# A change to a kernel

A Trainium2 kernel in raw Bass. Each change is traced through the code before it is run; then its result is given, and at the end why.

## The inputs

From the reference program:

~~~python
D_MODEL = 1024
BATCH = 1
SEQ = 512
DEPTH = 1
SSD_EXPAND = 2
SSD_D_INNER = SSD_EXPAND * D_MODEL
SSD_HEAD_DIM = 64
SSD_N_HEADS = SSD_D_INNER // SSD_HEAD_DIM
SSD_N_GROUPS = 4
SSD_HEADS_PER_GROUP = SSD_N_HEADS // SSD_N_GROUPS
SSD_D_STATE = 128
SSD_CONV_WIDTH = 4
SSD_CHUNK = 128
SSD_CONV_DIM = SSD_D_INNER + 2 * SSD_N_GROUPS * SSD_D_STATE
DT_MIN = 1e-3
DT_MAX = 1e-1
SC_WIDTH = D_MODEL
SC_CONV_WIDTH = 3
N_BRANCHES = 2
D_FF = 2816
FFN_CONV_WIDTH = 3
EPS = 1e-6
IN_SPLIT_SIZES = (SSD_D_INNER, SSD_CONV_DIM, SSD_N_HEADS,
                  SC_WIDTH, SC_WIDTH, SC_WIDTH, N_BRANCHES * D_MODEL)
D_IN_PROJ = sum(IN_SPLIT_SIZES)
HEAD_DIM = 64
MIX_WIDTH = D_MODEL
FOURIER_WIDTH = MIX_WIDTH // 2
ATTN_WIDTH = MIX_WIDTH - FOURIER_WIDTH
N_FOURIER_GROUPS = FOURIER_WIDTH // HEAD_DIM
N_SLOTS = ATTN_WIDTH // HEAD_DIM
DILATED_CONFIGS = ((128, 1), (512, 4), (2048, 16))
N_CFG = len(DILATED_CONFIGS)
N_ATTN_HEADS = N_SLOTS * N_CFG
NORM_EPS = 1e-6
def setup_inputs(seed=0):
    out = dict(first_inputs(seed))
    for name, value in second_inputs(seed + 1).items():
        if name != "x":
            out[name + "_2"] = value
    return out
def setup_inputs(seed=0):
    import zlib
    import numpy as np
    out = dict(_drawn_inputs(seed))
    spreads = {}
    factors = {'mix_post_g': 3.247,
     'ssd_conv_b': 8.0,
     'ssd_d': 4.335,
     'ssd_norm_g': 5.893,
     'ffn_pre_g': 2.853,
     'ffn_post_g': 3.795,
     'ffn_conv_b': 6.899,
     'norm_w_2': 6.819,
     'q_norm_w_2': 8.0,
     'k_norm_w_2': 8.0}
    for name, (base, spread) in spreads.items():
        noise = np.random.default_rng([zlib.crc32(name.encode()), seed]).standard_normal(out[name].shape)
        drawn = base * np.exp(spread * noise) if base else spread * noise
        out[name] = __import__('jax').numpy.asarray(drawn.astype(out[name].dtype))
    for name, factor in factors.items():
        out[name] = (out[name] * factor).astype(out[name].dtype)
    return out
~~~

## The kernel

This version passes the check below. Parts that the changes do not touch are left out, as marked.

~~~python
from contextlib import ExitStack
import numpy as np
import concourse.bass as bass
from concourse import mybir
ALU = mybir.AluOpType
ACT = mybir.ActivationFunctionType
AX = mybir.AxisListType
F32 = mybir.dt.float32
F32R = mybir.dt.float32r
P = 128
S = 512
NT = S // P
# ... lines 13 to 17 left out
SSD_HEADS, HEADS_G, GROUPS, HP, NSTATE = 32, 8, 4, 64, 128
FF_PAIRS = 2816 // P
CFG = 3
# ... lines 21 to 28 left out
N_ATT = 12
# ... lines 30 to 32 left out
R_GRP = 1
R_MIX = R_GRP + GROUPS * 24
R_UP = R_MIX + 3 * DB
R_ATT = R_UP + 2 * FF_PAIRS
E_GRP = 1
E_MIX = E_GRP + GROUPS * 16
E_UP = E_MIX + 3 * DB
E_ATT = E_UP + 2 * FF_PAIRS
E_OUT = E_ATT + 4 * N_ATT
NORM_A, NORM_B = (0, 1, 2, 4), (3, 5, 6, 7)
OUT_TILES = (0, 1, 2, 4, 5, 6, 3)
# ... lines 44 to 47 left out
COL = {}
_at = 0
for _n, _w in _widths:
    COL[_n] = _at
    _at += _w
NCOL = _at
def build(nc, arrays):
    with ExitStack() as ctx:
# ... lines 56 to 77 left out
        def sem(name):
            return ctx.enter_context(nc.semaphore(name))
# ... lines 80 to 82 left out
        tab = keep("tab", [P, NCOL])
# ... lines 84 to 152 left out
        act_hi = g("act_hi", [P, FF_PAIRS, S], F32R)
        act_lo = g("act_lo", [P, FF_PAIRS, S], F32R)
        at_hi = g("at_hi", [P, 2, S], F32R)
        at_lo = at("at_lo", GG_AT, [P, 2, S], F32R)
# ... lines 157 to 163 stand in the diff
        wfb = at("wfb", g.end(), [P, 4, P])
        dhd = at("dhd", g.end() + 2 * KB, [P, 2, P])
        vN = g("vN", [P, CFG, NT, P])
        sga = g("sga", [P, S])
        qk_next = g("qk_next", [P, 2 * CFG, S])
        vN_next = g("vN_next", [P, CFG, NT, P])
# ... lines 170 to 172 left out
        qsq_lo = g("qsq_lo", [P, S], F32R)
        head_r = g("head_r", [P, P], F32R)
        qrt = g("qrt", [P, 3, S])
        vT = g("vT", [P, S])
# ... lines 177 to 187 stand in the diff
        x2_dram = nc.dram_tensor("x2_dram", (P, NT, D), F32, kind="Internal").ap()
        raw_landed = [sem(f"raw_landed{i}") for i in range(4)]
        split_hi = sem("split_hi")
        split_done = sem("split_done")
        units_done = sem("units_done")
        half_done = sem("half_done")
        evacuated = sem("evacuated")
# ... lines 195 to 243 left out
        def norm_sems(k):
            return {n: sem(f"n{k}_{n}") for n in
                    ("product", "squared", "root", "inverse", "scaled", "added", "rows", "rows_act", "turned",
# ... lines 247 to 259 left out
        wf_in = sem("wf_in")
        wf_sums = sem("wf_sums")
        wf_ready = sem("wf_ready")
        bias_scaled = sem("bias_scaled")
# ... lines 264 to 274 stand in the diff
        qk_steps = sem("qk_steps")
        qk_moved = sem("qk_moved")
        v_turned = sem("v_turned")
        v_ready = sem("v_ready")
        v_moved = sem("v_moved")
        gate_moved = sem("gate_moved")
        scored = sem("scored")
        biased = sem("biased")
        exped = sem("exped")
        normed = sem("normed")
        p_turned = sem("p_turned")
        pt_ready = sem("pt_ready")
        attended = sem("attended")
# ... lines 288 to 293 left out
        start_at_one = [*acc_steps, group_root, chunk_steps, state_steps, mod_ready, gate_steps, biased,
                        pt_ready, decays, sc_steps, y_done, mix_steps, attended, ada_steps, units_done,
                        mod_sums, p_turned, ya_steps]
        ident = tab[:, COL["ident"]:COL["ident"] + P]
# ... lines 298 to 315 left out
        def is_first(p):
            return isinstance(p, int) and p == 0
        block = ctx.enter_context(nc.Block())
        @block.sync
        def _(sp):
            for signal in start_at_one:
                sp.sem_inc(signal, 1)
            sp.sem_inc(bias_scaled, NT)
            sp.dma_start(tab[:], arrays["table"]).then_inc(tab_in, 16)
# ... lines 325 to 354 left out
        def _(pool):
            def split(u, raw_slot, slot, landed):
# ... lines 357 to 360 left out
                nc.gpsimd.tensor_tensor(w_lo[:, slot], raw[:, raw_slot], w_hi[:, slot].bitcast(F32),
                                        ALU.subtract).then_inc(split_done, 1)
# ... lines 363 to 376 left out
        def _(pe):
# ... lines 378 to 396 left out
            def tiles(u, slot, bank, x_hi, x_lo, at_, of, ready=False, free=None, start=False, signal=None):
                if ready:
                    pe.wait_ge(split_done, u + 1)
                    pe.wait_ge(*free)
                for m, (t, k) in enumerate(zip(at_, of)):
                    w = slice(t * P, (t + 1) * P)
                    nc.tensor.matmul(ps[:, bank], w_hi[:, slot, w], x_hi[:, k], start=start and m == 0, stop=False)
                    nc.tensor.matmul(ps[:, bank], w_hi[:, slot, w], x_lo[:, k], start=False, stop=False)
                    mm = nc.tensor.matmul(ps[:, bank], w_lo[:, slot, w], x_hi[:, k], start=False,
                                          stop=signal is not None and m == len(of) - 1)
                if signal is not None:
                    mm.then_inc(signal, 1)
            def opening(units, results, x_hi, x_lo, sem_, first, step, free0, free1):
                for k in range(KT + 4):
                    if k < KT:
                        pe.wait_ge(sem_, first + step * k)
                    for n in range(2):
# ... lines 414 to 419 left out
                        bank, slot, w = results[n] % 2, units[n] % 2, slice(t * P, (t + 1) * P)
                        nc.tensor.matmul(ps[:, bank], w_hi[:, slot, w], x_hi[:, t], start=(t == 0), stop=False,
                                         skip_group_check=True)
                        nc.tensor.matmul(ps[:, bank], w_hi[:, slot, w], x_lo[:, t], start=False, stop=False,
                                         skip_group_check=True)
# ... lines 425 to 462 left out
            def group(g, behind):
                def u_(j):
                    return U_GRP + N_GRP * g + j
                def project(j):
                    if j < 2:
                        free = (acc_steps[j], 1 + 4 * g)
                    else:
                        free = (evacuated, E_GRP + 16 * g + j - 1)
# ... lines 471 to 489 left out
                def outputs(c):
# ... lines 491 to 494 left out
                    for h in range(HEADS_G):
                        rows, hc = slice(64 * (h % 2), 64 * (h % 2) + 64), slice(h * HP, (h + 1) * HP)
# ... lines 497 to 537 left out
                for n in range(DB):
                    if n < 2:
                        free = (evacuated, E_GRP + 16 * g + 15 + n)
                    else:
                        free = (acc_steps[n % 2], 1 + 4 * g + n // 2)
                    unit(u_(16 + n // 2), (1 + n // 2) % 2, (R_GRP + 16 + n) % 2, free, y_hi, y_lo,
                         tiles=4, at_k=4 * (n % 2), signal=half_done if n % 2 == 0 else units_done)
# ... lines 545 to 563 left out
            def by_class(u, slot, x_hi, x_lo, first=False, evacuated_before=None):
                pe.wait_ge(split_done, u + 1)
                for r in ((1, 2, 3, 0) if first else range(NT)):
                    if first and r == 0:
                        pe.wait_ge(evacuated, evacuated_before)
                    mm = one_class(r, slot, x_hi, x_lo, first, False)
                mm.then_inc(units_done, 1)
# ... lines 571 to 578 left out
            def last_by_class(u, slots, operands, n):
                pe.wait_ge(split_done, u + 1)
                for m, r in ((0, 0), (0, 1), (0, 2), (1, 0), (1, 1), (0, 3), (1, 2), (1, 3)):
# ... lines 582 to 584 left out
                    if r == NT - 1:
                        mm.then_inc(units_done, 1)
                    elif m == 1:
                        mm.then_inc(n["product"], 1)
            def norm(n, turned):
                pe.wait_ge(n["scaled"], NT)
                for r in range(NT):
                    if r:
                        pe.wait_ge(n["rows"], r)
# ... lines 594 to 637 left out
            def half(p, x):
                j = x // 2
                u = U_ATT + N_ATT * p + j
                if x % 2 == 0:
                    tiles(u, (U_ATT + j) % 2, (R_ATT + j) % 2, h_hi, h_lo, range(0, 4), range(0, 4),
                          ready=True, free=(evacuated, E_ATT + N_ATT * p + j - 1), start=True)
                    return
                tiles(u, (U_ATT + j) % 2, (R_ATT + j) % 2, h_hi, h_lo, range(4, 8), range(4, 8), signal=units_done)
                follow(p, j)
            def follow(p, j):
                if 1 <= j <= 6:
                    m = j - 1
                    pe.wait_ge(qsq_split, 6 * p + m + 1)
                    if m == 0:
                        pe.wait_ge(head_ready, 1)
# ... lines 653 to 659 stand in the diff
                    c = j - 7
                    pe.wait_ge(evacuated, E_ATT + N_ATT * p + 6 + c + 1)
                    if c:
                        pe.wait_ge(v_ready, 3 * p + c)
                    else:
                        pe.wait_ge(qk_root, 6 * p + 6)
                    for t in range(NT):
                        mm = nc.tensor.transpose(ps[:, 7, t * P:(t + 1) * P], vT[:, t * P:(t + 1) * P], ident)
                    mm.then_inc(v_turned, 1)
                if j >= 10:
# ... lines 670 to 672 left out
                    else:
                        pe.wait_ge(v_ready, 3 * p + 3)
                        pe.wait_ge(wf_ready, 2)
                        pe.wait_ge(evacuated, E_ATT + N_ATT * p + 10)
                    for t in range(2 * m, 2 * m + 2):
                        mm = nc.tensor.matmul(ps[:, 7, (t % 2) * 256:(t % 2) * 256 + 256], ufT[:, t * P:(t + 1) * P],
                                              blocks(wf, p), start=True, stop=True)
# ... lines 680 to 718 stand in the diff
            follow(0, 1)
            for x in range(4, 2 * N_ATT):
                half(0, x)
                if x == 7:
# ... lines 723 to 764 stand in the diff
            pe.wait_ge(evacuated, E_OUT + 8)
            slot = U_LAST % 2
            for hv in range(2):
                w = slice(hv * S, (hv + 1) * S)
                for t in range(NT):
                    bank = 4 * hv + t
                    out, q = ps[:, bank], slice(t * P, (t + 1) * P)
                    if bank == 7:
                        pe.wait_ge(out_added, DB)
                    nc.tensor.matmul(out, yo_hi[:, 7, q], w_hi[:, slot, w], start=True, stop=False)
                    nc.tensor.matmul(out, yo_hi[:, 7, q], w_lo[:, slot, w], start=False, stop=False)
                    nc.tensor.matmul(out, yo_lo[:, 7, q], w_hi[:, slot, w], start=False,
                                     stop=True).then_inc(out_sums, 1)
        @block.scalar
        def _(act):
# ... lines 780 to 783 left out
            for t in range(NT):
                if t:
                    act.wait_ge(row_stats, t)
                A(junk[:], x_tok[:, t], ACT.Square, accum_out=small[:, 8 + t:9 + t]).then_inc(row_stats, 1)
            act.wait_ge(row_stats, 4)
            act.wait_ge(setup, 3)
            A(small[:, 12:16], small[:, 8:12], ACT.Sqrt, bias=eps[:, 0:1], scale=1.0 / D).then_inc(row_stats, 1)
            for b in range(DB):
                act.wait_ge(x_turned, b + 1)
                A(xn[:, b], ps[:, 4 + b % 4], ACT.Copy).then_inc(xn_ready, 1)
            act.wait_ge(mod0_ready, 2)
            act.wait_ge(xn_ready, DB)
            for b in range(DB):
                A(h_hi[:, b], xn[:, b], ACT.Identity, bias=mod[:, b:b + 1],
                  scale=coef[:, 0, b:b + 1]).then_inc(h_hi_ready, 1)
            A(dtw[:, 7, 0:SSD_HEADS], col("a_log", 0, SSD_HEADS), ACT.Exp).then_inc(dt_act, 1)
            act.wait_ge(units_done, 1 + 1)
            A(dtr[:, 0], ps[0:SSD_HEADS, 0], ACT.Identity,
              bias=tab[0:SSD_HEADS, COL["dt_bias"]:COL["dt_bias"] + 1]).then_inc(evacuated, 1)
# ... lines 803 to 805 left out
            A(dtw[:, 1], dtw[:, 1], ACT.Exp, scale=-1.0).then_inc(dt_act, 1)
            act.wait_ge(dt_turned, 2)
            A(dtr[:, 1], ps[0:SSD_HEADS, 3], ACT.Copy).then_inc(dt_act, 1)
            act.wait_ge(dt_act, 4)
            act.dma_start(acs_dram, dtr[:, 1]).then_inc(acs_stored, 16)
            with act.Fori(0, GROUPS) as g:
# ... lines 812 to 816 left out
                def out_of(j, unit_no):
                    act.wait_ge(units_done, 1 + U_GRP + N_GRP * g + unit_no + 1)
                def conv_in(j):
# ... lines 820 to 824 left out
                    bank = ps[:, (R_GRP + j) % 2]
# ... lines 826 to 828 left out
                    A(cv[:, j % 2], bank, ACT.Identity, bias=col("conv", (6 * g + j) * 5 + 4),
                      scale=col("conv", (6 * g + j) * 5 + 3)).then_inc(evacuated, 1)
                def conv_silu(j):
# ... lines 832 to 834 left out
                    if j >= 2:
                        act.wait_ge(conv_out, 6 * g + j + 1)
                        A(yg[:, j - 2], xcT[:, j - 2], ACT.Identity,
                          scale=col("d_skip", 4 * g + j - 2)).then_inc(skip_ready, 1)
                def z(b):
                    out_of(6 + b, 6 + b)
                    A(zs[:, b], ps[:, (R_GRP + 6 + b) % 2], ACT.Silu).then_inc(evacuated, 1)
                def chunk(c):
# ... lines 843 to 847 left out
                    for h in range(HEADS_G):
                        ins = A(dec[:, c % 2, h], abc[:, c % 2, h], ACT.Relu,
                                bias=acsN[:, c, bass.ds(HEADS_G * g + h, 1)], scale=-1.0)
# ... lines 851 to 921 left out
            def norm(n, unit_no, then, scale, shift):
# ... lines 923 to 937 left out
                def rows(r):
# ... lines 939 to 950 left out
                def full(b):
# ... lines 952 to 954 left out
                    A(hn[:, b % 4], ps[:, b], ACT.Identity, scale=scale(b), **shift(b)).then_inc(n["full_act"], 1)
                def hi(b):
                    act.wait_ge(n["full_dve" if b % 2 else "full_act"], b // 2 + 1)
                    A(h_hi[:, b], hn[:, b % 4], ACT.Copy).then_inc(n["hi"], 1)
# ... lines 959 to 967 left out
            def up_round(i):
                def tap_in(j):
                    act.wait_ge(units_done, 1 + U_UP + 4 * i + j + 1)
# ... lines 971 to 973 left out
                    A(fcv[:, j], ps[:, (R_UP + j) % 2], ACT.Identity, bias=col("ffn_w", 16 * i + 4 * j + 3),
                      scale=col("ffn_w", 16 * i + 4 * j + 2)).then_inc(evacuated, 1)
# ... lines 976 to 978 left out
                def hi(p):
                    act.wait_ge(ffn_steps, 4 + 4 * i + 2 * p + 1)
                    A(blocks(act_hi, 2 * i + p), af[:, p], ACT.Copy).then_inc(act_hi_ready, 1)
# ... lines 982 to 989 left out
            def stage_hi(k, j):
                act.wait_ge(act_hi_ready, k + 1)
                A(permuted(at_hi[:, j]), natural(blocks(act_hi, k)), ACT.Copy).then_inc(staged_hi, 1)
# ... lines 993 to 998 left out
            with act.Fori(1, FF_PAIRS // 2) as i:
                for j in range(2):
                    act.wait_ge(units_done, 1 + U_DOWN + 2 * i + j - 1)
                    stage_hi(2 * i + j, j)
            def loads():
# ... lines 1004 to 1006 left out
                act.dma_start(dft[:], arrays["dft"]).then_inc(att_in, 16)
                act.dma_start(bias[:], arrays["dist"]).then_inc(att_in, 16)
            norm(n2, U_DOWN + FF_PAIRS - 1, loads, lambda b: col("nw2", b), lambda b: {})
            def take_head_transforms():
                act.wait_ge(wf_sums, 1)
                for m in range(2):
                    A(wf[:, 2 * m:2 * m + 2], ps[:, 2 + m].rearrange("p (b w) -> p b w", b=2),
                      ACT.Copy).then_inc(wf_ready, 1)
            def take(p, j):
                act.wait_ge(units_done, 1 + U_ATT + N_ATT * p + j + 1)
                bank = ps[:, (R_ATT + j) % 2]
                first = is_first(p)
                if j < 6:
# ... lines 1020 to 1023 left out
                    A(qk_next[:, j], bank, ACT.Copy)
                    A(qsq[:], bank, ACT.Square)
                    A(qsq_hi[:], bank, ACT.Square).then_inc(evacuated, 1)
                elif j < 9:
                    if not (first and j == 6):
                        act.wait_ge(v_turned, 3 * p + j - 6)
                    A(vT[:], bank, ACT.Copy).then_inc(evacuated, 1)
                elif j == 9:
                    if not first:
                        act.wait_ge(fv_done, 2 * p)
# ... lines 1034 to 1040 stand in the diff
                        act.wait_ge(gate_moved, p)
                    A(sga_next[:], bank, ACT.Silu).then_inc(evacuated, 1)
                if 1 <= j <= 6:
                    m = j - 1
# ... lines 1045 to 1047 left out
                    A(qrt[:, m % 3], ps[:, 7], ACT.Sqrt, bias=eps[:, 1:2] if m < 3 else eps[:, 0:1],
                      scale=1.0 if m < 3 else 1.0 / HP).then_inc(qk_root, 1)
                if 7 <= j <= 9:
# ... lines 1051 to 1054 left out
                    A(vN_next[:, c], ps[:, 7].rearrange("p (t w) -> p t w", t=NT), ACT.Copy).then_inc(v_ready, 1)
                if j >= 10:
                    m = j - 10
                    act.wait_ge(fv_done, 2 * p + m + 1)
                    if m == 0 and not first:
                        act.wait_ge(ft_done, p)
                    A(fv[:, 2 * m:2 * m + 2], ps[:, 7].rearrange("p (t w) -> p t w", t=2),
                      ACT.Copy).then_inc(fv_ready, 1)
# ... lines 1063 to 1081 stand in the diff
                A(blocks(yo_hi, 4 + a), ya[:], ACT.Copy).then_inc(ya_hi_ready, 1)
            act.wait_ge(n2["lo"], DB)
            A(head_r[:], head_ones, ACT.Copy).then_inc(head_ready, 1)
            for j in range(N_ATT):
                take(0, j)
                if j == 4:
                    take_head_transforms()
            act.wait_ge(x2_stored, 16)
# ... lines 1090 to 1118 stand in the diff
                for t in range(NT):
                    cols = slice(hv * S, (hv + 1) * S)
                    act.wait_ge(out_steps, 4 * hv + t + 1)
                    act.dma_start(out[:, t, cols], x_res[:, t, cols]).then_inc(out_stored, 16)
            act.wait_ge(out_stored, 16 * 8)
        @block.vector
        def _(dve):
            V = nc.vector
            TT, STT, TS = V.tensor_tensor, V.scalar_tensor_tensor, V.tensor_scalar
            V.memset(ones[:], 1.0).then_inc(setup, 1)
            V.memset(eps[:, 0:1], EPS).then_inc(setup, 1)
            V.memset(eps[:, 1:2], HP * EPS).then_inc(setup, 1)
            V.memset(ev[:, :, 0:3], 0.0).then_inc(setup, 1)
            V.memset(scp[:, 0:2], 0.0).then_inc(setup, 1)
            def ada_start(m):
                for k in range(8):
                    n = 8 * m + k
                    dve.wait_ge(ada0_in[k], 16 * (m + 1))
                    if k == 0:
                        TS(acc0[:, m], ada0[:, k], small[:, k:k + 1], None, ALU.mult).then_inc(ada0_steps, 1)
                    else:
                        dve.wait_ge(ada0_steps, n)
                        STT(acc0[:, m], ada0[:, k], small[:, k:k + 1], acc0[:, m], ALU.mult,
                            ALU.add).then_inc(ada0_steps, 1)
# ... lines 1143 to 1145 left out
            V.reciprocal(small[:, 16:20], small[:, 12:16]).then_inc(setup, 1)
            dve.wait_ge(setup, 6)
            for t in range(NT):
                TS(x_tok[:, t], x_tok[:, t], small[:, 16 + t:17 + t], None, ALU.mult).then_inc(row_scaled, 1)
            ada_start(1)
            dve.wait_ge(mod0_sums, 2)
            TT(mod[:, 0:16], ps[:, 2, 0:16], col("ada_b", 0, 16), ALU.add).then_inc(mod0_ready, 1)
            dve.wait_ge(mod0_ready, 1)
            STT(coef[:, 0], mod[:, 8:16], 1.0, col("g_pre", 0, DB), ALU.add, ALU.mult).then_inc(mod0_ready, 1)
            dve.wait_ge(mod0_ready, 2)
            dve.wait_ge(xn_ready, DB)
            for b in range(DB + 1):
                if b < DB:
                    if b >= 2:
                        dve.wait_ge(h_lo_ready, b - 1)
                    TS(hf[:, b % 2], xn[:, b], coef[:, 0, b:b + 1], mod[:, b:b + 1], ALU.mult,
                       ALU.add).then_inc(hf_ready, 1)
                if b:
                    dve.wait_ge(hf_ready, b)
                    dve.wait_ge(h_hi_ready, b)
                    TT(h_lo[:, b - 1], hf[:, (b - 1) % 2], h_hi[:, b - 1].bitcast(F32),
                       ALU.subtract).then_inc(h_lo_ready, 1)
# ... lines 1168 to 1188 left out
            V.tensor_copy(acsN[:].rearrange("p c h -> p (c h)"), ps[:, 5, P:2 * P]).then_inc(dt_tokens, 1)
            dve.wait_ge(dt_tokens, 1)
            dve.wait_ge(acc_cleared, 1)
            with dve.Fori(0, GROUPS) as g:
                def ada_piece(n):
# ... lines 1194 to 1196 left out
                    if k == 0:
                        dve.wait_ge(mod_sums, 1 + g)
                        TS(part, ada_raw[:, hv], w, None, ALU.mult).then_inc(ada_steps, 1)
                    else:
                        dve.wait_ge(ada_steps, 1 + 16 * g + n - 1)
                        STT(part, ada_raw[:, hv], w, part, ALU.mult, ALU.add).then_inc(ada_steps, 1)
                def conv(j):
                    dve.wait_ge(evacuated, E_GRP + 16 * g + j + 1)
# ... lines 1205 to 1321 left out
            with dve.Fori(0, 2) as i:
                for j in range(4):
                    at_ = 16 * i + 4 * j
# ... lines 1325 to 1328 left out
                    TT(mixf[:, j % 2], gts[:, j % 2, 0], gts[:, j % 2, 2], ALU.add).then_inc(mix_steps, 1)
                    dve.wait_ge(mix_hi_ready, 4 * i + j + 1)
                    TT(permuted(blocks(mix_lo, 4 * i + j)), natural(mixf[:, j % 2]),
                       permuted(blocks(mix_hi, 4 * i + j)).bitcast(F32), ALU.subtract).then_inc(mix_steps, 1)
            def norm(n, m, scale, shift):
# ... lines 1334 to 1337 left out
                def rows(r):
                    dve.wait_ge(n["inverse"], NORM_B[r] + 1)
                    TS(br[:, r], xr[:, r], small[:, 28 + r:29 + r], None, ALU.mult).then_inc(n["rows"], 1)
                for r in range(NT):
# ... lines 1342 to 1348 left out
                    TT(xr[:, r], xr[:, r], br[:, r], ALU.add).then_inc(n["added"], 1)
# ... lines 1350 to 1354 left out
                def full(b):
# ... lines 1356 to 1358 left out
                    TS(hn[:, b % 4], ps[:, b], scale(b), shift(b), ALU.mult,
                       *((ALU.add,) if shift(b) is not None else ())).then_inc(n["full_dve"], 1)
                def lo(b):
                    dve.wait_ge(n["hi"], b + 1)
                    TT(h_lo[:, b], hn[:, b % 4], h_hi[:, b].bitcast(F32), ALU.subtract).then_inc(n["lo"], 1)
# ... lines 1364 to 1373 left out
            for j in range(4):
                V.memset(fe[:, j, 0:2], 0.0).then_inc(ffn_taps, 2)
            V.memset(af[:, 0, 0:1], 0.0).then_inc(ffn_steps, 4)
            def up_round(i):
                for p in range(2):
                    for j in (2 * p, 2 * p + 1):
                        dve.wait_ge(evacuated, E_UP + 4 * i + j + 1)
                        for k in range(2):
                            if k:
                                dve.wait_ge(ffn_taps, 8 + 8 * i + 2 * j + 1)
                            STT(fcv[:, j], fe[:, j, k:k + S], col("ffn_w", 16 * i + 4 * j + k), fcv[:, j],
                                ALU.mult, ALU.add).then_inc(ffn_taps, 1)
                    dve.wait_ge(ffn_taps, 8 + 8 * i + 4 * p + 4)
                    dve.wait_ge(ffn_silu, 2 * i + p + 1)
                    TT(af[:, p], fcv[:, 2 * p], fcv[:, 2 * p + 1], ALU.mult).then_inc(ffn_steps, 1)
                    dve.wait_ge(act_hi_ready, 2 * i + p + 1)
                    TT(blocks(act_lo, 2 * i + p), af[:, p], blocks(act_hi, 2 * i + p).bitcast(F32),
                       ALU.subtract).then_inc(ffn_steps, 1)
            def stage_lo(k, j):
                dve.wait_ge(ffn_steps, 4 + 2 * k + 2)
                V.tensor_copy(permuted(at_lo[:, j]), natural(blocks(act_lo, k))).then_inc(staged_lo, 1)
# ... lines 1395 to 1399 left out
            with dve.Fori(1, FF_PAIRS // 2) as i:
                for j in range(2):
                    dve.wait_ge(units_done, 1 + U_DOWN + 2 * i + j - 1)
                    stage_lo(2 * i + j, j)
            norm(n2, 1, lambda b: col("nw2", b), lambda b: None)
            def scale_qk(p, j):
                dve.wait_ge(qk_root, 6 * p + j + 1)
                V.reciprocal(qrt[:, j % 3], qrt[:, j % 3]).then_inc(qk_steps, 1)
                dve.wait_ge(qk_steps, 12 * p + 2 * j + 1)
                STT(qk_next[:, j], qk_next[:, j], col("qk_w", 6 * p + j), qrt[:, j % 3], ALU.mult,
                    ALU.mult).then_inc(qk_steps, 1)
            def split_squares(p, j):
                dve.wait_ge(evacuated, E_ATT + N_ATT * p + j + 1)
                if not (is_first(p) and j == 0):
                    dve.wait_ge(qk_total, 6 * p + j)
                TT(qsq_lo[:], qsq[:], qsq_hi[:].bitcast(F32), ALU.subtract).then_inc(qsq_split, 1)
# ... lines 1416 to 1422 stand in the diff
                V.tensor_copy(sga[:], sga_next[:]).then_inc(gate_moved, 1)
            def split_y(source, gate, y, steps, hi_ready, pair, at_block):
                TT(y[:], source, gate, ALU.mult).then_inc(steps, 1)
                dve.wait_ge(hi_ready, pair + 1)
# ... lines 1427 to 1452 stand in the diff
                    scale_qk(0, j - 1)
            scale_qk(0, 5)
            move_qk(0)
# ... lines 1456 to 1473 stand in the diff
            def add_block(n):
                dve.wait_ge(out_turned, n + 1)
# ... lines 1476 to 1488 stand in the diff
            for m in range(8):
                hv, t = m // 4, m % 4
                dve.wait_ge(out_sums, m + 1)
                x = x_res[:, t, hv * S:(hv + 1) * S]
                TT(x, x, ps[:, m], ALU.add).then_inc(out_steps, 1)
def lay_out(i):
    f = {k: np.ascontiguousarray(np.asarray(v, np.float32)) for k, v in i.items()}
    def blocks_of(w):
        k, n = w.shape
        return w.reshape(k // P, P, n // P, P).transpose(2, 1, 0, 3)
    def column(v):
        return v.reshape(-1, P).T
    zero = np.zeros
    w_in = f["w_in"][0]
    cut = np.cumsum([2048, 3072, SSD_HEADS, D, D, D])
# ... lines 1504 to 1506 left out
    units.append(blocks_of(np.concatenate([dt, zero((D, P - SSD_HEADS), np.float32)], 1))[0])
# ... lines 1508 to 1540 left out
    t["head_ones"] = np.kron(np.eye(2, dtype=np.float32), np.ones((HP, HP), np.float32))
# ... lines 1542 to 1546 left out
    cw = np.concatenate([f["ssd_conv_w"][0], f["ssd_conv_b"]], 0).reshape(5, 24, P)
    order = [b for g in range(GROUPS) for b in (16 + g, 20 + g, 4 * g, 4 * g + 1, 4 * g + 2, 4 * g + 3)]
    t["conv"] = cw[:, order].transpose(2, 1, 0).reshape(P, 120)
    t["d_skip"] = column(np.repeat(f["ssd_d"][0], HP))
    t["ssd_g"] = column(f["ssd_norm_g"][0])
    t["sc_w"] = f["sc_conv_w"][0].reshape(3, DB, P).transpose(2, 1, 0).reshape(P, 3 * DB)
    fw = np.concatenate([f["ffn_conv_w"][0], f["ffn_conv_b"]], 0).reshape(4, 2, FF_PAIRS, P)
    t["ffn_w"] = fw.transpose(3, 2, 1, 0).reshape(P, 8 * FF_PAIRS)
    qk = [f[n].reshape(CFG, 4, P) for n in ("q_norm_w_2", "k_norm_w_2")]
    t["qk_w"] = np.stack(qk).transpose(3, 2, 0, 1).reshape(P, 24)
    t["dt_bias"] = np.concatenate([f["ssd_dt_bias"][0], zero(P - SSD_HEADS, np.float32)])[:, None]
    t["a_log"] = np.repeat(f["ssd_a_log"], P, 0)
    table = np.concatenate([t[n] for n, _ in _widths], 1)
# ... lines 1560 to 1566 stand in the diff
    i1 = np.arange(P)
    dist = np.full((P, NT, 6 * P), MASKED)
    near = np.abs(i1[:, None] - i1[None])
    for r in range(NT):
        far = np.abs((4 * i1 + r)[:, None] - tok[None])
        dist[:, r, :S] = np.where(far <= 64, -far, MASKED)
        dist[:, r, S:S + P] = np.where(near <= 64, -4.0 * near, MASKED)
        dist[:, r, S + P:] = np.where(near % 4 == 0, -4.0 * near, MASKED)
    wfo = zero((P, 4, P), np.float32)
# ... lines 1576 to 1578 left out
    return {
        "stream": stream,
        "ada": f["ada_w"][0].reshape(8, P, 6, D).transpose(2, 0, 1, 3).reshape(48, P, D),
        "table": table,
        "x": f["x"][0].reshape(NT, P, D).transpose(1, 0, 2),
        "x_classes": f["x"][0].reshape(P, NT, D),
        "dft": dft.astype(np.float32),
# ... lines 1586 to 1599 left out
~~~

## The check

Each version is built for the chip and then run in the instruction-level simulator with its race detector on. The run must end, and the outputs must be finite and agree with the reference within bounds. A version can fail by a data race, a semaphore race, a deadlock, NaN or inf, wrong values, a read of memory that it has not written, or a refusal by the build. The simulator fills memory that was never written with NaN and refuses most reads of bytes that still belong to an earlier tile.

## Change 1, to the kernel above

~~~diff
--- before.py
+++ after.py
@@ -157,7 +157,7 @@
         g = area(FREE, END)
         yo_hi = g("yo_hi", [P, DB, S], F32R)
         yo_lo = g("yo_lo", [P, DB, S], F32R)
-        dft = g("dft", [P, 2, NT, S])
+        dft = g("dft", [P, 2, NT, S // 2])
         bias = g("bias", [P, NT, 6 * P])
         wf = g("wf", [P, 4, 2 * P])
         qk = g("qk", [P, 2 * CFG, S])
@@ -177,11 +177,12 @@
         ufT = g("ufT", [P, S])
         sgf = g("sgf", [P, S])
         fv = g("fv", [P, NT, 2 * P])
-        pr = g("pr", [P, 6 * P])
+        pr = g("pr", [P, 2, 6 * P])
         yf = g("yf", [P, S])
         ya = g("ya", [P, S])
-        stat = g("stat", [P, 4])
-        pt = g("pt", [P, 6 * P])
+        stat = g("stat", [P, 2, 4])
+        pt = g("pt", [P, 2, 6 * P])
+        todd = g("todd", [P, S // 2])
         x_res = at("x_res", H_AT, [P, NT, D])
         ps = ctx.enter_context(nc.psum_tensor("ps", [P, 8, S], F32))
         acs_dram = nc.dram_tensor("acs_dram", (SSD_HEADS, S), F32, kind="Internal").ap()
@@ -264,11 +265,13 @@
         fv_done = sem("fv_done")
         fv_ready = sem("fv_ready")
         ft_done = sem("ft_done")
+        odd_ready = sem("odd_ready")
         yf_steps = sem("yf_steps")
         yf_hi_ready = sem("yf_hi_ready")
         ya_steps = sem("ya_steps")
         ya_hi_ready = sem("ya_hi_ready")
         head_ready = sem("head_ready")
+        head_doubled = sem("head_doubled")
         qsq_split = sem("qsq_split")
         qk_total = sem("qk_total")
         qk_root = sem("qk_root")
@@ -653,7 +656,7 @@
                     if m:
                         pe.wait_ge(qk_root, 6 * p + m)
                     elif not is_first(p):
-                        pe.wait_ge(yf_steps, 2 * p - 1)
+                        pe.wait_ge(yf_steps, 4 * p - 2)
                     nc.tensor.matmul(ps[:, 7], head_r[:], qsq_hi[:], start=True, stop=False)
                     nc.tensor.matmul(ps[:, 7], head_r[:], qsq_lo[:], start=False, stop=True).then_inc(qk_total, 1)
                 if 7 <= j <= 9:
@@ -680,39 +683,48 @@
                     mm.then_inc(fv_done, 1)
             def token_transform(a):
                 pe.wait_ge(fv_ready, 2 * a + 2)
-                for t in range(NT):
-                    nc.tensor.matmul(ps[:, 7], fv[:, t, 0:P], dft[:, 0, t], start=(t == 0), stop=False)
-                    mm = nc.tensor.matmul(ps[:, 7], fv[:, t, P:2 * P], dft[:, 1, t], start=False,
-                                          stop=(t == NT - 1))
+                for odd in range(2):
+                    out = ps[:, 7, odd * (S // 2):(odd + 1) * (S // 2)]
+                    for t in (odd, odd + 2):
+                        nc.tensor.matmul(out, fv[:, t, 0:P], dft[:, 0, t], start=(t < 2), stop=False)
+                        mm = nc.tensor.matmul(out, fv[:, t, P:2 * P], dft[:, 1, t], start=False, stop=(t >= 2))
                 mm.then_inc(ft_done, 1)
-            def scores(a, n):
-                rows, r = slice(64 * (n // 4), 64 * (n // 4) + 64), n % 4
+            def scores(a, r):
                 q = slice(r * P, (r + 1) * P)
-                if n == 0:
+                if r == 0:
                     pe.wait_ge(qk_moved, a + 1)
-                pe.wait_ge(biased, 1 + 8 * a + n)
-                nc.tensor.matmul(ps[:, 2], qk[rows, 0, q], qk[rows, CFG], start=True, stop=True)
-                nc.tensor.matmul(ps[:, 3, 0:P], qk[rows, 1, q], qk[rows, CFG + 1, q], start=True, stop=True)
-                nc.tensor.matmul(ps[:, 3, P:2 * P], qk[rows, 2, q], qk[rows, CFG + 2, q], start=True,
-                                 stop=True).then_inc(scored, 1)
-            def turn_p(a, n):
+                pe.wait_ge(biased, 1 + 8 * a + 2 * r)
+                pe.wait_ge(pt_ready, 1 + 8 * a + 2 * r)
+                for out_bank, at_, cfg, keys in ((0, 0, 0, slice(0, S)), (1, 0, 1, q), (1, P, 2, q)):
+                    for h in range(2):
+                        rows = slice(64 * h, 64 * h + 64)
+                        width = S if cfg == 0 else P
+                        mm = nc.tensor.matmul(ps[:, 2 + 2 * h + out_bank, at_:at_ + width], qk[rows, cfg, q],
+                                              qk[rows, CFG + cfg, keys], start=True, stop=True)
+                mm.then_inc(scored, 1)
+            def turn_p(a, r, h):
+                n = 2 * r + h
                 pe.wait_ge(normed, 16 * a + 2 * n + 2)
-                pe.wait_ge(pt_ready, 1 + 8 * a + n)
+                if h == 0:
+                    pe.wait_ge(biased, 1 + 8 * a + 2 * r + 2)
+                else:
+                    pe.wait_ge(pt_ready, 1 + 8 * a + n)
                 for m in range(6):
                     mm = nc.tensor.transpose(ps[:, 4 + m // 4, (m % 4) * P:(m % 4 + 1) * P],
-                                             pr[:, m * P:(m + 1) * P], ident)
+                                             pr[:, h, m * P:(m + 1) * P], ident)
                 mm.then_inc(p_turned, 1)
-            def attend(a, n):
-                rows, r = slice(64 * (n // 4), 64 * (n // 4) + 64), n % 4
-                pe.wait_ge(pt_ready, 1 + 8 * a + n + 1)
-                if n == 0:
+            def attend(a, r):
+                pe.wait_ge(pt_ready, 1 + 8 * a + 2 * r + 2)
+                if r == 0:
                     pe.wait_ge(v_moved, a + 1)
                     pe.wait_ge(ya_steps, 1 + 2 * a)
                 for m in range(6):
                     cfg, tile = (0, m) if m < 4 else (m - 3, r)
-                    mm = nc.tensor.matmul(ps[rows, 6, r * P:(r + 1) * P], vN[:, cfg, tile, rows],
-                                          pt[:, m * P:(m + 1) * P], start=(r == 0 and m == 0),
-                                          stop=(m == 5), skip_group_check=True)
+                    for h in range(2):
+                        rows = slice(64 * h, 64 * h + 64)
+                        mm = nc.tensor.matmul(ps[rows, 6, r * P:(r + 1) * P], vN[:, cfg, tile, rows],
+                                              pt[:, h, m * P:(m + 1) * P], start=(r == 0 and m == 0),
+                                              stop=(m == 5), skip_group_check=True)
                 mm.then_inc(attended, 1)
             opening((U_ATT, U_ATT + 1), (R_ATT, R_ATT + 1), h_hi, h_lo, n2["lo"], 1, 1,
                     (n2["full_act"], 1), (n2["full_dve"], 1))
@@ -723,42 +735,59 @@
                     head_transforms()
             pe.wait_ge(att_in, 16 * 2)
             with pe.Fori(0, 3) as a:
-                for n in range(8):
-                    scores(a, n)
-                    half(a + 1, 3 * n)
-                    half(a + 1, 3 * n + 1)
-                    if n == 0:
+                for r in range(NT):
+                    scores(a, r)
+                    half(a + 1, 6 * r)
+                    half(a + 1, 6 * r + 1)
+                    if r == 0:
                         token_transform(a)
-                    turn_p(a, n)
-                    half(a + 1, 3 * n + 2)
-                    attend(a, n)
+                    half(a + 1, 6 * r + 2)
+                    turn_p(a, r, 0)
+                    half(a + 1, 6 * r + 3)
+                    turn_p(a, r, 1)
+                    half(a + 1, 6 * r + 4)
+                    half(a + 1, 6 * r + 5)
+                    attend(a, r)
             def out_turn(n):
                 pe.wait_ge(evacuated, E_OUT + n + 1)
                 if n:
                     pe.wait_ge(out_added, n)
                 else:
-                    pe.wait_ge(yf_steps, 2 * 3 + 1)
+                    pe.wait_ge(yf_steps, 4 * 3 + 2)
                 src = (ufT, sgf)[n % 2]
                 for r in range(NT):
                     mm = nc.tensor.transpose(ps[:, 7, r * P:(r + 1) * P], src[:, r * P:(r + 1) * P], ident)
                 mm.then_inc(out_turned, 1)
-            for n in range(8):
+            def out_tiles(n, last):
                 u, bank = U_OUT + n, (R_ATT + n) % 2
-                scores(3, n)
-                if n == 0:
-                    token_transform(3)
-                tiles(u, u % 2, bank, yo_hi, yo_lo, range(0, 4), OUT_TILES[0:4], ready=True,
-                      free=(evacuated, E_OUT + n - 1), start=True)
-                if n:
-                    out_turn(n - 1)
-                turn_p(3, n)
-                if n == 0:
-                    attend(3, n)
-                    pe.wait_ge(ya_steps, 1 + 2 * 3)
-                    pe.wait_ge(yf_steps, 2 * 4)
-                tiles(u, u % 2, bank, yo_hi, yo_lo, range(4, 7), OUT_TILES[4:7], signal=units_done)
-                if n:
-                    attend(3, n)
+                if last:
+                    tiles(u, u % 2, bank, yo_hi, yo_lo, range(4, 7), OUT_TILES[4:7], signal=units_done)
+                else:
+                    tiles(u, u % 2, bank, yo_hi, yo_lo, range(0, 4), OUT_TILES[0:4], ready=True,
+                          free=(evacuated, E_OUT + n - 1), start=True)
+            scores(3, 0)
+            token_transform(3)
+            out_tiles(0, False)
+            turn_p(3, 0, 0)
+            out_tiles(1, False)
+            turn_p(3, 0, 1)
+            pe.wait_ge(ya_steps, 1 + 2 * 3)
+            pe.wait_ge(yf_steps, 4 * 4)
+            out_tiles(0, True)
+            attend(3, 0)
+            out_tiles(1, True)
+            out_turn(0)
+            for r in range(1, NT):
+                scores(3, r)
+                out_tiles(2 * r, False)
+                out_turn(2 * r - 1)
+                out_tiles(2 * r, True)
+                turn_p(3, r, 0)
+                out_tiles(2 * r + 1, False)
+                out_turn(2 * r)
+                turn_p(3, r, 1)
+                out_tiles(2 * r + 1, True)
+                attend(3, r)
             out_turn(7)
             pe.wait_ge(ya_steps, 1 + 2 * 4)
             pe.wait_ge(split_done, U_LAST + 1)
@@ -1034,7 +1063,7 @@
                     A(ufT[:], bank, ACT.Copy).then_inc(evacuated, 1)
                 elif j == 10:
                     if not first:
-                        act.wait_ge(yf_steps, 2 * p - 1)
+                        act.wait_ge(yf_steps, 4 * p - 1)
                     A(sgf[:], bank, ACT.Silu).then_inc(evacuated, 1)
                 else:
                     if not first:
@@ -1063,19 +1092,23 @@
             def move_v(p):
                 act.wait_ge(v_ready, 3 * p + 3)
                 if not is_first(p):
-                    act.wait_ge(attended, 1 + 8 * p)
+                    act.wait_ge(attended, 1 + 4 * p)
                 A(vN[:], vN_next[:], ACT.Copy).then_inc(v_moved, 1)
-            def exp(a, n):
-                act.wait_ge(biased, 1 + 8 * a + n + 1)
-                A(pr[:], pr[:], ACT.Exp, bias=stat[:, 0:1], scale=-1.0,
-                  accum_out=stat[:, 1:2]).then_inc(exped, 1)
-            def pt_out(a, n):
-                act.wait_ge(p_turned, 1 + 8 * a + n + 1)
-                act.wait_ge(attended, 1 + 8 * a + n)
-                A(pt[:], ps[:, 4:6].rearrange("p b w -> p (b w)")[:, 0:6 * P], ACT.Copy).then_inc(pt_ready, 1)
-                A(bias[:, n % 4], bias[:, n % 4], ACT.Copy, scale=0.5).then_inc(bias_scaled, 1)
+            def exp(a, r, h):
+                act.wait_ge(biased, 1 + 8 * a + 2 * r + h + 1)
+                A(pr[:, h], pr[:, h], ACT.Exp, bias=stat[:, h, 0:1], scale=-1.0,
+                  accum_out=stat[:, h, 1:2]).then_inc(exped, 1)
+            def pt_out(a, r, h):
+                act.wait_ge(p_turned, 1 + 8 * a + 2 * r + h + 1)
+                act.wait_ge(attended, 1 + 4 * a + r)
+                A(pt[:, h], ps[:, 4:6].rearrange("p b w -> p (b w)")[:, 0:6 * P], ACT.Copy).then_inc(pt_ready, 1)
+            def scale_bias(r):
+                A(bias[:, r], bias[:, r], ACT.Copy, scale=0.25).then_inc(bias_scaled, 1)
+            def take_odd(a):
+                act.wait_ge(ft_done, a + 1)
+                A(todd[:], ps[:, 7, S // 2:S], ACT.Copy).then_inc(odd_ready, 1)
             def hi_fourier(a):
-                act.wait_ge(yf_steps, 2 * a + 1)
+                act.wait_ge(yf_steps, 4 * a + 3)
                 A(blocks(yo_hi, a), yf[:], ACT.Copy).then_inc(yf_hi_ready, 1)
             def hi_attention(a):
                 act.wait_ge(ya_steps, 1 + 2 * a + 1)
@@ -1090,29 +1123,45 @@
             move_v(0)
             act.wait_ge(att_in, 16 * 2)
             with act.Fori(0, 3) as a:
-                for n in range(8):
-                    exp(a, n)
-                    take(a + 1, 3 * n // 2)
-                    pt_out(a, n)
-                    if n == 0:
+                for r in range(NT):
+                    exp(a, r, 0)
+                    exp(a, r, 1)
+                    scale_bias(r)
+                    take(a + 1, 3 * r)
+                    if r == 0:
+                        take_odd(a)
+                    pt_out(a, r, 0)
+                    if r == 0:
                         hi_fourier(a)
-                    if n % 2:
-                        take(a + 1, (3 * n + 1) // 2)
+                    take(a + 1, 3 * r + 1)
+                    pt_out(a, r, 1)
+                    take(a + 1, 3 * r + 2)
                 hi_attention(a)
                 move_v(a + 1)
             act.wait_ge(units_done, 1 + U_OUT)
             for hv in range(2):
                 cols = slice(hv * S, (hv + 1) * S)
                 act.dma_start(x_res[:, :, cols], x2_dram[:, :, cols]).then_inc(x_res_in[hv], 16)
-            for n in range(8):
-                exp(3, n)
-                pt_out(3, n)
-                if n == 0:
-                    hi_fourier(3)
+            def take_out(n):
                 act.wait_ge(units_done, 1 + U_OUT + n + 1)
                 if n >= 2:
                     act.wait_ge(out_turned, n - 1)
                 A((ufT, sgf)[n % 2][:], ps[:, (R_ATT + n) % 2], ACT.Copy).then_inc(evacuated, 1)
+            exp(3, 0, 0)
+            exp(3, 0, 1)
+            take_odd(3)
+            pt_out(3, 0, 0)
+            hi_fourier(3)
+            pt_out(3, 0, 1)
+            take_out(0)
+            take_out(1)
+            for r in range(1, NT):
+                exp(3, r, 0)
+                exp(3, r, 1)
+                take_out(2 * r)
+                pt_out(3, r, 0)
+                pt_out(3, r, 1)
+                take_out(2 * r + 1)
             hi_attention(3)
             out = arrays["out"].rearrange("(i r) d -> i r d", r=NT)
             for hv in range(2):
@@ -1416,7 +1465,7 @@
             def move_qk(p):
                 dve.wait_ge(qk_steps, 12 * p + 12)
                 if not is_first(p):
-                    dve.wait_ge(scored, 8 * p)
+                    dve.wait_ge(scored, 4 * p)
                 V.tensor_copy(qk[:], qk_next[:]).then_inc(qk_moved, 1)
             def move_gate(p):
                 dve.wait_ge(evacuated, E_ATT + N_ATT * p + 12)
@@ -1427,26 +1476,44 @@
                 TT(blocks(yo_lo, at_block), y[:], blocks(yo_hi, at_block).bitcast(F32),
                    ALU.subtract).then_inc(steps, 1)
             def fourier(a):
-                dve.wait_ge(ft_done, a + 1)
+                dve.wait_ge(odd_ready, a + 1)
+                if not is_first(a):
+                    dve.wait_ge(yf_steps, 4 * a)
+                even = ps[:, 7, 0:S // 2].rearrange("p (r i) -> p r i", r=NT)
+                odd = todd[:].rearrange("p (r i) -> p r i", r=NT)
+                for late, op in ((0, ALU.add), (1, ALU.subtract)):
+                    TT(yf[:].rearrange("p (r w i) -> p r w i", r=NT, w=2)[:, :, late], even, odd,
+                       op).then_inc(yf_steps, 1)
+                dve.wait_ge(yf_steps, 4 * a + 2)
                 dve.wait_ge(evacuated, E_ATT + N_ATT * a + 11)
-                split_y(ps[:, 7], sgf[:], yf, yf_steps, yf_hi_ready, a, a)
+                split_y(yf[:], sgf[:], yf, yf_steps, yf_hi_ready, a, a)
             def attention(a):
-                dve.wait_ge(attended, 1 + 8 * a + 8)
+                dve.wait_ge(attended, 1 + 4 * a + 4)
                 dve.wait_ge(gate_moved, a + 1)
                 split_y(ps[:, 6], sga[:], ya, ya_steps, ya_hi_ready, a, 4 + a)
-            def add_bias(a, n):
-                dve.wait_ge(scored, 8 * a + n + 1)
-                dve.wait_ge(bias_scaled, 8 * a + n + 1)
+            def add_bias(a, r, h):
+                n = 2 * r + h
+                dve.wait_ge(scored, 4 * a + r + 1)
+                dve.wait_ge(bias_scaled, 4 * a + r + 1)
                 dve.wait_ge(p_turned, 1 + 8 * a + n)
-                V.memset(stat[:, 3:4], 0.0)
+                V.memset(stat[:, h, 3:4], 0.0)
                 V.tensor_tensor_reduce(
-                    pr[:], ps[:, 2:4].rearrange("p b w -> p (b w)")[:, 0:6 * P], bias[:, n % 4],
-                    -1.0, 3e38, ALU.add, ALU.min, stat[:, 0:1]).then_inc(biased, 1)
-            def normalise(a, n):
+                    pr[:, h], ps[:, 2 + 2 * h:4 + 2 * h].rearrange("p b w -> p (b w)")[:, 0:6 * P], bias[:, r],
+                    (-1.0, -0.5)[h], 3e38, ALU.add, ALU.min, stat[:, h, 0:1]).then_inc(biased, 1)
+            def normalise(a, r, h):
+                n = 2 * r + h
                 dve.wait_ge(exped, 8 * a + n + 1)
-                V.reciprocal(stat[:, 2:3], stat[:, 1:2]).then_inc(normed, 1)
+                V.reciprocal(stat[:, h, 2:3], stat[:, h, 1:2]).then_inc(normed, 1)
                 dve.wait_ge(normed, 16 * a + 2 * n + 1)
-                TS(pr[:], pr[:], stat[:, 2:3], None, ALU.mult).then_inc(normed, 1)
+                TS(pr[:, h], pr[:, h], stat[:, h, 2:3], None, ALU.mult).then_inc(normed, 1)
+            def softmax(a, r):
+                add_bias(a, r, 0)
+                add_bias(a, r, 1)
+                normalise(a, r, 0)
+                normalise(a, r, 1)
+            doubled = tab[64:P, COL["qk_w"]:COL["qk_w"] + 24].rearrange("p (a j) -> p a j", a=4)[:, :, 0:CFG]
+            TS(doubled, doubled, 2.0, None, ALU.mult).then_inc(head_doubled, 1)
+            dve.wait_ge(head_doubled, 1)
             for j in range(6):
                 split_squares(0, j)
                 if j:
@@ -1456,18 +1523,22 @@
             move_gate(0)
             dve.wait_ge(att_in, 16 * 2)
             with dve.Fori(0, 3) as a:
-                for n in range(8):
-                    add_bias(a, n)
-                    normalise(a, n)
-                    if n == 0:
-                        fourier(a)
-                        split_squares(a + 1, 0)
-                    elif n < 7:
-                        if n in (1, 3):
-                            split_squares(a + 1, (3 * n - 1) // 2)
-                        scale_qk(a + 1, n - 1)
-                        if n <= 3:
-                            split_squares(a + 1, (3 * n + 1) // 2)
+                softmax(a, 0)
+                split_squares(a + 1, 0)
+                fourier(a)
+                split_squares(a + 1, 1)
+                scale_qk(a + 1, 0)
+                split_squares(a + 1, 2)
+                softmax(a, 1)
+                split_squares(a + 1, 3)
+                scale_qk(a + 1, 1)
+                split_squares(a + 1, 4)
+                scale_qk(a + 1, 2)
+                split_squares(a + 1, 5)
+                softmax(a, 2)
+                for j in range(3, 6):
+                    scale_qk(a + 1, j)
+                softmax(a, 3)
                 move_qk(a + 1)
                 attention(a)
                 move_gate(a + 1)
@@ -1476,13 +1547,13 @@
                 dve.wait_ge(x_res_in[n // 4], 16)
                 x = x_res[:, :, n * P:(n + 1) * P]
                 TT(x, x, ps[:, 7].rearrange("p (r c) -> p r c", r=NT), ALU.add).then_inc(out_added, 1)
-            for n in range(8):
-                add_bias(3, n)
-                normalise(3, n)
-                if n == 0:
-                    fourier(3)
-                else:
-                    add_block(n - 1)
+            softmax(3, 0)
+            fourier(3)
+            add_block(0)
+            for r in range(1, NT):
+                softmax(3, r)
+                add_block(2 * r - 1)
+                add_block(2 * r)
             attention(3)
             add_block(7)
             dve.wait_ge(out_added, DB)
@@ -1560,7 +1631,8 @@
     assert table.shape == (P, NCOL)
     tok = np.arange(S).reshape(P, NT).T.reshape(-1)
     angle = 2 * np.pi * (np.outer(tok, tok) % S) / S
-    dft = np.stack([np.cos(angle), np.sin(angle)]).reshape(2, NT, P, S).transpose(2, 0, 1, 3)
+    early = (angle.reshape(S, NT, 2, P // 2)[:, :, 0]).reshape(S, S // 2)
+    dft = np.stack([np.cos(early), np.sin(early)]).reshape(2, NT, P, S // 2).transpose(2, 0, 1, 3)
     ch = 2 * np.pi * (np.outer(np.arange(HP), np.arange(HP)) % HP) / HP
     scale = 1 / np.sqrt(S * HP)
     dft_head = np.stack([np.kron(np.eye(2), m) for m in (np.cos(ch) * scale, -np.sin(ch) * scale)], 1)
~~~

### Trace

1. Diff in order, no judgement.
- Areas: `dft` halves to [P, 2, NT, S // 2]; `pr`, `pt`, `stat` gain a head axis of 2; `todd` [P, 256] is new.
- Semaphores `odd_ready` and `head_doubled` are new.
- PE `follow`: the wait on `yf_steps` becomes `4 * p - 2`.
- PE `token_transform`: two halves of bank 7, even and odd tiles.
- PE `scores`: both heads per r, banks 2–3 (head 0) and 4–5 (head 1), one `scored` per r. `turn_p(a, r, h)`: `biased` awaited for h = 0, banks 4–5 written. `attend`: both heads, one `attended` per r, bank 6.
- PE loops over r, and the output tail is rearranged.
- ACT: `exp`, `pt_out`, `scale_bias`, `take_odd`, the loop and tail; constants in `move_v`, the sgf wait and `hi_fourier`.
- DVE: `move_qk`, `fourier`, `attention`, `add_bias`, `normalise`, `softmax`, `doubled`, the loop and tail.
- Host: `dft` keeps only the early half of the frequencies.

2. Space, per partition. `dft` goes from 2·4·512·4 = 16384 to 8192 bytes, so −8192. `pr` +3072, `pt` +3072, `todd` +1024, `stat` +16: +7184. The net is −1008 bytes of data, so this area shrinks. The addresses after `dft` shift with the allocator; `wfb` and `dhd` hang on `g.end()`, taken before the grown buffers. Nothing here is refused for size.

3. Is the half transform right? With `tok = 4i + r`, the late frequencies have i + 64, that is tok + 256, and the angle gains πn for token n. Tile t holds the tokens of class t, so its parity is t. Even tiles 0, 2 keep their sign, odd tiles 1, 3 flip: late = even − odd. `late, op in ((0, ALU.add), (1, ALU.subtract))` does that. The column r·64 + i of the half maps to `(r w i)` with w = late. The second half's `start=True` clears the written-bits of the whole bank 7, but the first half's two-tile group has already ended, and the Trainium skill's PSUM page says data survives that clearing. The TT has one PSUM input (`even`), the other in `todd`, which is legal.

4. `doubled`: who writes and reads it? `tab[64:P, ...]` is scaled by 2 in place for q weights (j 0..2 of each a), on DVE, and `dve.wait_ge(head_doubled, 1)` stands before the first `scale_qk`, also DVE. Head 1's scores are thus doubled, and the factor −0.5 in `add_bias` against head 0's −1.0 undoes it, leaving the bias halved for head 1. With `scale=0.25` per r in `scale_bias`, the slopes per pair follow the earlier 0.5 per head if the heads are ordered pairwise. The values agree in form.

5. Banks 4–5 now serve two users: head 1's scores and the transposes. `scores(a, r)` waits `pt_ready` at 1 + 8a + 2r, meaning both previous `pt_out` reads are finished. Row tiles: rows 0–63 write only banks 2–3 and rows 64–127 only banks 4–5, so two different row tiles never write one bank. `turn_p(a, r, 0)` must not overwrite head 1's scores before they are read, and `pe.wait_ge(biased, 1 + 8 * a + 2 * r + 2)` guards this: it asks for both `add_bias` calls of this r. The hazard itself is covered; what that wait costs needs the other side.

6. What does `add_bias` wait for? `n = 2 * r + h`, then `dve.wait_ge(p_turned, 1 + 8 * a + n)`. `p_turned` is in `start_at_one`, so it begins at 1, and `turn_p` adds 1 per call. By hand, a = 0, r = 0:
- `add_bias(0, 0, 0)`: scored ≥ 1, bias_scaled ≥ 1 (begins at NT = 4), p_turned ≥ 1. It passes; biased goes 1 → 2.
- `add_bias(0, 0, 1)`: scored ≥ 1, bias_scaled ≥ 1, p_turned ≥ 1 + 0 + 1 = 2. The semaphore is at 1, and the increment to 2 comes from the first `turn_p(0, 0, 0)`.
- `turn_p(0, 0, 0)`: normed ≥ 0 + 0 + 2 = 2, and with h = 0 biased ≥ 1 + 0 + 0 + 2 = 3. Biased 3 is the increment of `add_bias(0, 0, 1)`.
Each waits on the other.

7. Is there a way out of the circle? Question one: can some other instruction raise `p_turned`? The printed increments are the start value and `turn_p`; calls of `turn_p` run in order on PE, first (0, 0, 0). Question two: can normed reach 2 without the second add? `softmax` lists `add_bias(a, r, 0)`, `add_bias(a, r, 1)`, `normalise(a, r, 0)`, so on DVE's one stream `normalise` stands behind the blocked wait and normed stays at 0. This is a second arm of the same cycle. Question three: could the count of 2 be a harmless old value? In the earlier code one `pr` was shared and n heads turned was the right count; with `pr[:, h]` head 1 in round r needs only turns up to the previous round, but the constant asks for this round's head 0. No schedule satisfies it.

8. Remaining engines at that point. ACT does `exp(0, 0, 0)` at biased 2, then `exp(0, 0, 1)` needs biased 3 and stops, so `take(1, 0)` never runs. PE passes `scores(0, 0)` and `half(1, 0)`, `half(1, 1)`, then `token_transform(0)`; `half(1, 2)` waits on `evacuated` from `take(1, 0)`, which is behind ACT's stop. All three engines are held. A middle trip (a = 1, r = 2) would give the same shape: add waits p_turned 1 + 8 + 5 = 14, which `turn_p(1, 2, 0)` makes, needing biased 1 + 8 + 4 + 2 = 15, made by that add. The last round in the tail, `softmax(3, 3)`, has it too.

9. Could another fault be met first? Before the stall, the first new accesses are the `doubled` write (ordered), the first scores into banks 2–5 and `token_transform(0)` into bank 7 after `fv_ready` 2, whose ACT reads of bank 7 are complete. `start=True` on each score writes fresh data. The omitted lines around bank 4–5's last use by norm n2 are not shown, yet `scores(0, 0)` waits `qk_moved`, which follows the whole first projection, so those readers lie far back. The `yf_steps` constants (4 per pair: two adds, product, low part) fit: 4p − 2 after the even bank read, 4p − 1 after the product, 4a + 3 for the hi part.

10. Weighing: the arithmetic, layout and bank changes close; the circle between `add_bias(a, r, 1)` waiting on `p_turned` and `turn_p(a, r, 0)` waiting on `biased` is certain on every schedule and comes in the first round of the first loop trip. Forecast: a deadlock at a = 0, r = 0, before any output is stored.

Verdict before the run: it deadlocks (chance of passing: 2 in 100).

### Result

The version deadlocked.

~~~text
DeadlockException: Deadlock detected!
simulate(): machine quiescent with 12 timeline(s) still parked — deadlock:
  Core 0: PE waits for DVE, DVE waits for PE.
  The program has branches, so an instruction said to be still to come may never run.
  Core 0: PE is stuck at I-3731 (RegisterAlu, just before kernel.py:713): normed (Sem231) is 0 and must be >= 2. DVE I-7538 (Reciprocal, kernel.py:1506) would add 1, but comes 3 instructions after I-7535, where DVE is stuck; 31 more instructions would add to it.
  Core 0: DVE is stuck at I-7535 (Memset, kernel.py:1499): p_turned (Sem232) is 1 and must be >= 2. PE I-3738 (Matmult, kernel.py:713) would add 1, but comes 6 instructions after I-3731, where PE is stuck; 15 more instructions would add to it.
  Core 0: PL is stuck at I-7993 (FusedRegOps, just before 
~~~

## Trying a fix

Steps 6 and 7 found this: DVE at 7535 sees `p_turned` 1, needs 2; PE at 3731 sees `normed` 0, needs 2. The wait must count only turns of earlier rounds. The message is cut at PL. No other printed wait has this slip.

~~~diff
--- before.py
+++ after.py
@@ -1493,8 +1493,7 @@
                 split_y(ps[:, 6], sga[:], ya, ya_steps, ya_hi_ready, a, 4 + a)
             def add_bias(a, r, h):
-                n = 2 * r + h
                 dve.wait_ge(scored, 4 * a + r + 1)
                 dve.wait_ge(bias_scaled, 4 * a + r + 1)
-                dve.wait_ge(p_turned, 1 + 8 * a + n)
+                dve.wait_ge(p_turned, 1 + 8 * a + 2 * r)
                 V.memset(stat[:, h, 3:4], 0.0)
                 V.tensor_tensor_reduce(
~~~

With start value 1, the count 1 + 8a + 2r means both turns of every earlier round, so both halves of `pr` are free and no turn of this round is asked for. Later turns follow the wait through `biased`. The later circles through `pt_ready`, `qk_total` and `yf_steps` close when walked. What remains is a fault the stall hid: the wait on `yf_steps` for 0 at a = 0, or an overlap in left-out layout. Chance of passing: 83 in 100.

The patched version passed the check.

The pass confirms the circle and shows that the waits, counts and layout past the stall hold in the simulator, the wait on `yf_steps` for 0 included; the patched version was not run on a chip. The patch cures the fault. It gives up no overlap: for head 0 it also counts the last head 1 turn, which `scores(a, r)` already awaits through `pt_ready`. The forecast's left-out layout was a guess, named only as a risk.

## Why change 1 failed

The deciding rule comes from the code: a wait inside `softmax` may count only turns that do not need a later part of the same `softmax`. Before the change, `normalise` of n followed `add_bias` of n directly, so each turn could happen before the next add.

A chip would hang too: the waits are real semaphore waits, and the hang page of the Trainium skill lists unsatisfiable semaphore waits among the causes. It was not run there.

The trace in hindsight. Steps 6 and 7 decided it, and their arithmetic holds.

Step 8 is false in "`half(1, 2)` waits on `evacuated` from `take(1, 0)`". With p = 1, j = 1 the wait is `E_ATT + N_ATT * p + j - 1` = E_ATT + 12, which the twelve `take(0, j)` calls reach. PE therefore gets through `half(1, 2)` and parks in `turn_p`, as the message shows.

Step 10 names the circle by the `biased` wait. PE parks on the `normed` wait, which stands before it; step 7 had called that "a second arm".

The pass of the patched version shows that, in the simulator, steps 3 to 5 hide no further failure. Step 9 leaned on left-out lines about banks 4–5. It is also false there that `qk_moved` "follows the whole first projection": `move_qk(0)` waits only for `qk_steps` 12, the six q and k units. What puts `scores(0, 0)` behind the whole projection is PE's own order, after every `half(0, x)`.

To carry over. When a loop over single items is regrouped into pairs, recount each reuse wait against the new issue order: a count that named the previous item may now name a step of the same round that waits on work queued behind it.
